# A change to a kernel

A Trainium2 kernel in raw Bass. Each change is traced through the code before it is run; then its result is given, and at the end why.

## The inputs

From the reference program:

~~~python
D_MODEL = 1024
BATCH = 1
SEQ = 1024
DEPTH = 1
POOL_WIDTH = D_MODEL // 2
POOL_WINDOWS = (2, 4, 8, 16)
POOL_GROUP = POOL_WIDTH // len(POOL_WINDOWS)
LRU_WIDTH = D_MODEL - POOL_WIDTH
LRU_HEADS = 8
LRU_HEAD_DIM = LRU_WIDTH // LRU_HEADS
CONV_WIDTH = 4
LRU_C = 8.0
MIX_WIDTH = POOL_WIDTH + LRU_WIDTH
IN_WIDTH = POOL_WIDTH + 2 * LRU_WIDTH
D_FF = ((8 * D_MODEL // 3 + 255) // 256) * 256
EPS = 1e-6
kernel_name = "hymba_pool_rglru_block"
_drawn_inputs = setup_inputs
def setup_inputs(seed: int = 0) -> dict:
    key = jax.random.key(seed)
    ks = jax.random.split(key, 24)
    f32 = jnp.float32
    def nrm(k, shape, fan_in):
        return jax.random.normal(k, shape, f32) * (fan_in ** -0.5)
    def gain(k, shape):
        return 1.0 + 0.05 * jax.random.normal(k, shape, f32)
    x = jax.random.normal(ks[0], (BATCH, SEQ, D_MODEL), f32)
    ln1_g = gain(ks[1], (DEPTH, D_MODEL))
    w_in = nrm(ks[2], (DEPTH, D_MODEL, IN_WIDTH), D_MODEL)
    pool_w = nrm(ks[3], (DEPTH, len(POOL_WINDOWS), POOL_GROUP, POOL_GROUP), POOL_GROUP)
    pool_scale = 1.0 + 0.1 * jax.random.normal(ks[4], (DEPTH, POOL_WIDTH), f32)
    conv_w = nrm(ks[5], (DEPTH, CONV_WIDTH, LRU_WIDTH), CONV_WIDTH)
    conv_b = 0.02 * jax.random.normal(ks[6], (DEPTH, LRU_WIDTH), f32)
    w_a = nrm(ks[7], (DEPTH, LRU_HEADS, LRU_HEAD_DIM, LRU_HEAD_DIM), LRU_HEAD_DIM)
    b_a = 0.02 * jax.random.normal(ks[8], (DEPTH, LRU_WIDTH), f32)
    w_i = nrm(ks[9], (DEPTH, LRU_HEADS, LRU_HEAD_DIM, LRU_HEAD_DIM), LRU_HEAD_DIM)
    b_i = 0.02 * jax.random.normal(ks[10], (DEPTH, LRU_WIDTH), f32)
    u = jax.random.uniform(ks[11], (DEPTH, LRU_WIDTH), f32, minval=0.9, maxval=0.999)
    s = u ** (1.0 / LRU_C)
    lam = jnp.log(s) - jnp.log1p(-s)
    gn_pool_g = gain(ks[12], (DEPTH, POOL_WIDTH))
    gn_lru_g = gain(ks[13], (DEPTH, LRU_WIDTH))
    w_out = nrm(ks[14], (DEPTH, MIX_WIDTH, D_MODEL), MIX_WIDTH)
    ln2_g = gain(ks[15], (DEPTH, D_MODEL))
    w_ffn_gate = nrm(ks[16], (DEPTH, D_MODEL, D_FF), D_MODEL)
    w_ffn_up = nrm(ks[17], (DEPTH, D_MODEL, D_FF), D_MODEL)
    w_ffn_down = nrm(ks[18], (DEPTH, D_FF, D_MODEL), D_FF)
    lnf_g = gain(ks[19], (D_MODEL,))
    return {"x": x, "ln1_g": ln1_g, "w_in": w_in, "pool_w": pool_w, "pool_scale": pool_scale,
            "conv_w": conv_w, "conv_b": conv_b, "w_a": w_a, "b_a": b_a, "w_i": w_i, "b_i": b_i,
            "lam": lam, "gn_pool_g": gn_pool_g, "gn_lru_g": gn_lru_g, "w_out": w_out,
            "ln2_g": ln2_g, "w_ffn_gate": w_ffn_gate, "w_ffn_up": w_ffn_up,
            "w_ffn_down": w_ffn_down, "lnf_g": lnf_g}
def setup_inputs(seed=0):
    import zlib
    import numpy as np
    out = dict(_drawn_inputs(seed))
    spreads = {}
    factors = {'b_a': 21.86, 'b_i': 8.0}
    for name, (base, spread) in spreads.items():
        noise = np.random.default_rng([zlib.crc32(name.encode()), seed]).standard_normal(out[name].shape)
        drawn = base * np.exp(spread * noise) if base else spread * noise
        out[name] = __import__('jax').numpy.asarray(drawn.astype(out[name].dtype))
    for name, factor in factors.items():
        out[name] = (out[name] * factor).astype(out[name].dtype)
    return out
~~~

## The kernel

This version passes the check below. Parts that the changes do not touch are left out, as marked.

~~~python
from contextlib import ExitStack
import concourse.bass as bass
from concourse import mybir
F32 = mybir.dt.float32
F32R = mybir.dt.float32r
ALU = mybir.AluOpType
AX = mybir.AxisListType
ACT = mybir.ActivationFunctionType
P = 128
KIB = 1024
def hymba_pool_rglru_block(nc, x, ln1_g, w_in, pool_w, pool_scale, conv_w, conv_b, w_a, b_a, w_i, b_i,
                           lam, gn_pool_g, gn_lru_g, w_out, ln2_g, w_gate, w_up, w_down, lnf_g, out):
    S, D = x.shape[1], x.shape[2]
    HALF = S // 2
    TT = S // P
    KT = D // P
    GW = pool_w.shape[1] * pool_w.shape[2]
    GT = GW // P
    TAPS = conv_w.shape[1]
    HD = w_a.shape[2]
    F = w_gate.shape[2]
    FT = F // P
    NP = FT // 2
    KH = KT // 2
# ... lines 25 to 38 left out
    with ExitStack() as ctx:
        BASE = (nc.sbuf_base + 255) // 256 * 256
        ctx.enter_context(nc.sbuf_tensor("arena", [P, 207 * 256], F32))
        def at(name, kib, shape, dt=F32):
            return nc.alloc_sbuf_tensor_at(name, shape, dt, offset=BASE + int(kib * KIB))
        h = at("h", 0, [P, TT, D])
        nT_hi = at("nT_hi", 32, [P, KT, S], F32R)
        nT_lo = at("nT_lo", 64, [P, KT, S], F32R)
# ... lines 47 to 64 left out
        ub = [at(f"ub{s}", 190.25 + 4.125 * s, [P, PAD + S]) for s in range(2)]
        wo_hi = [at("wo_hi0", 120, [P, GT, 512], F32R), at("wo_hi1", 136, [P, GT, 512], F32R), None,
# ... lines 67 to 79 stand in the diff
        xs2 = [at(f"xs2_{s}", 116 - 4 * s, [P, D]) for s in range(2)]
        raw = [at(f"raw{b}", (168.25, 152.25)[b], [P, KH, S]) for b in range(2)]
        T_lo = [at(f"T_lo{b}", (168.25, 152.25)[b], [P, KH, S], F32R) for b in range(2)]
        T_hi23 = at("T_hi23", 120, [P, KH, S], F32R)
        T_hi14 = at("T_hi14", 136, [P, KH, S], F32R)
        T_AT = {"T2": (T_hi23, 0, 1, 1), "T3": (T_hi23, 1, 0, 1), "T1": (T_hi14, 0, 0, 0), "T4": (T_hi14, 1, 1, 0)}
        gu_raw = [at(f"gu_raw{s}", 96 + 8 * s, [P, 2, KT, P]) for s in range(2)]
        RING = 4
        RING_AT = (184.25, 188.25, 192.25, 112)
        r_hi = [at(f"r_hi{s}", RING_AT[s], [P, KH, P], F32R) for s in range(RING)]
# ... lines 90 to 101 stand in the diff
        def part(base, first, tokens):
            return [base + 4 * (first + k) + 2 * tokens for k in range(KH)]
# ... lines 104 to 153 left out
        psum = [ctx.enter_context(nc.psum_tensor(f"bank{b}", [P, 512], F32)) for b in range(8)]
        pj, pg, pt = psum[0:4], psum[4:6], psum[6:8]
        def sem(name):
            return ctx.enter_context(nc.semaphore(name))
# ... lines 158 to 164 left out
        gu_in = [sem(f"gu_in{s}") for s in range(2)]
        gate_1_in = sem("gate_1_in")
        hid_out, hid_a11_out, hid_a12_out = sem("hid_out"), sem("hid_a11_out"), sem("hid_a12_out")
# ... lines 168 to 179 left out
        nlo_a_ok = sem("nlo_a_ok")
        r_lo_ok = sem("r_lo_ok")
        sq_ok = sem("sq_ok")
        sd_ok = sem("sd_ok")
        n_hi_ok = sem("n_hi_ok")
# ... lines 185 to 200 left out
        raw_ok = sem("raw_ok")
        t_hi_ok = sem("t_hi_ok")
        r_hi_ok = sem("r_hi_ok")
        m1_ok = sem("m1_ok")
        silu1_ok, silu2_ok = sem("silu1_ok"), sem("silu2_ok")
# ... lines 206 to 221 left out
        op_evac = sem("op_evac")
        nlo_b_ok = sem("nlo_b_ok")
        t_ok = sem("t_ok")
        t_lo_ok = sem("t_lo_ok")
        wsum_ok = sem("wsum_ok")
        u2_ok, u3_ok, c22_ok, c21_ok, c12_ok = (sem(n) for n in ("u2_ok", "u3_ok", "c22_ok", "c21_ok", "c12_ok"))
        hid1_ok, hid2_ok = sem("hid1_ok"), sem("hid2_ok")
# ... lines 229 to 244 left out
        poolmm_ok = sem("poolmm_ok")
# ... lines 246 to 252 stand in the diff
        VEC, row = {}, 0
# ... lines 254 to 260 left out
        def f32(ap):
            return ap.bitcast(F32)
        def heads(b):
            return slice(b * HD, (b + 1) * HD)
        def cols(c):
            return slice(c * P, (c + 1) * P)
# ... lines 267 to 272 left out
        wo_raw = w_raw[:].rearrange("p s k n -> p (s k n)").rearrange("p (k n) -> p k n", k=GT)
        OUT = [(q, m) for q in range(2) for m in range(TT)] + [(q, m) for m in range(TT) for q in (2, 3)]
        WO_ORDER = (0, 1, 3, 2)
        def y_parts(g, m):
            if g == 0:
# ... lines 278 to 325 stand in the diff
            for at_, name in ((4 + k, "T3"), (7 + k, "T2"), (3 * NP + 4 + k, "T1"), (4 * NP + 1 + k, "T4")):
# ... lines 327 to 338 left out
        D_QUAD = {"M6": (0, 1), "M2": (0, 0), "M7": (1, 1), "M5": (1, 1), "M4": (1, 0), "M3": (0, 1)}
# ... lines 340 to 380 left out
        def _(sp_q):
# ... lines 382 to 442 left out
            def load_gu(f):
                for w, view in enumerate((w_gate_v, w_up_v)):
                    sp_q.dma_start(gu_raw[f % 2][:, w], view[:, :, cols(f)]).then_inc(gu_in[f % 2], 16)
            sp_q.wait_ge(wo_hi_ok, 4)
            sp_q.wait_ge(wo_lo_ok, 4)
# ... lines 448 to 454 stand in the diff
            def store_first(p):
                sp_q.wait_ge(hid1_ok, 2 * p + 2)
                put(p, "A11", hid[0][0][:], hid_a11_out)
                put(p, "A12", hid[1][0][:], hid_a12_out)
            def store_second(p):
                sp_q.wait_ge(hid2_ok, 2 * p + 2)
                put(p, "A22", hid[1][1][:])
                sp_q.wait_ge(hsum_ok, 4 * p + 4)
                put(p, "S1", hsum["S1"][:])
                put(p, "S3", hid[0][1][:])
# ... lines 465 to 471 stand in the diff
                    store_second((f - 3) // 2)
            def load_h(s):
                sp_q.wait_ge(r_lo_ok, entry(FT - 2, "M3") + 1)
                sp_q.wait_ge(hid_a11_out, 16 * (s + 1))
                sp_q.dma_start(h_raw[s][:], hid_ops[s, 0]).then_inc(h_raw_in[s], 16)
            def load_dn(lo, hi):
                for j in range(lo, hi):
                    b, k = DN_ORDER[j]
                    kh, dh = int(b[0]) - 1, int(b[1]) - 1
# ... lines 481 to 524 left out
        def _(pool):
            steps = 0
            def step(ins):
                nonlocal steps
                steps += 1
                ins.then_inc(zeroed, 1)
                pool.wait_ge(zeroed, steps)
# ... lines 532 to 547 left out
            def add_lru_squares(g):
# ... lines 549 to 551 left out
                pool.tensor_tensor(ssum[1][:], ssum[1][:], ssq_next[:], ALU.add).then_inc(ssum_ok, 1)
# ... lines 553 to 561 stand in the diff
                pool.tensor_tensor(lo_of(n)[:], a_block(f, name), f32(hi_of(n)[:]), ALU.subtract)\
                    .then_inc(r_lo_ok, 1)
# ... lines 564 to 571 left out
                    add_lru_squares(3)
# ... lines 573 to 579 stand in the diff
                split_entry(n)
        @block.scalar
        def _(act):
# ... lines 583 to 600 left out
            def nT_hi_part(n):
                for b in range(2):
                    act.wait_ge(xT_ok, 2 * n + b + 1)
                    bank = pt_of(n)[b]
# ... lines 605 to 612 stand in the diff
                src_ = h[:, t, :] if n < TT or n >= 2 * TT else h[:, t, :].rearrange("p (a b) -> p a b", a=KH)
                act.activation(scratch, src_, ACT.Square, accum_out=ssq[:, n:n + 1]).then_inc(sq_ok, 1)
# ... lines 615 to 806 left out
            def hi_entry(n):
# ... lines 808 to 827 stand in the diff
                act.copy(hi_of(n)[:], a_block(f, name)).then_inc(r_hi_ok, 1)
# ... lines 829 to 841 left out
            def first_half_squares(m):
                act.wait_ge(op_evac, 2 * TT + 2 * m + 1)
                if m > 0:
                    act.wait_ge(sq_ok, TT + m)
                act.activation(sq_scr[:], h[:, m, 0:512], ACT.Square, accum_out=ssq_a[:, m:m + 1]).then_inc(sq_half_ok, 1)
            def second_half_squares(m):
                act.wait_ge(op_evac, 2 * TT + 2 * m + 2)
# ... lines 849 to 855 stand in the diff
                    hi_entry(4)
                if m >= 2:
                    nT_hi_part(TT + m - 2)
# ... lines 859 to 861 left out
                if 3 <= m <= 6:
# ... lines 863 to 889 stand in the diff
                act.wait_ge(t_ok, 7 + g if name == "T4" else 3 * g + {"T1": 1, "T3": 2, "T2": 3}[name])
                if tile is T_hi14:
# ... lines 892 to 916 stand in the diff
                    act.wait_ge(r_lo_ok, NE)
# ... lines 918 to 938 left out
            def split_dn(s):
# ... lines 940 to 943 left out
                elif pr in ("M1", "M3"):
                    act.wait_ge(dn_in[D_BLOCK[pr], k], 32 if pr == "M3" else 16)
                else:
                    act.wait_ge(dsum_ok, dsum_count(DSUM_OF[pr], k))
# ... lines 948 to 961 stand in the diff
                        split_h(1)
                    if f == FT - 1 and pr == "M5":
# ... lines 964 to 1044 left out
        def _(dve):
            steps = finished = 0
            def step(ins):
                nonlocal steps
                steps += 1
                ins.then_inc(dve_step, 1)
                dve.wait_ge(dve_step, steps)
# ... lines 1052 to 1234 left out
                dve.tensor_scalar(y[1][:, g, :], y[1][:, g, :], v("gn_lru", g), None, ALU.mult).then_inc(lru_y, 1)
            def split_wo(q):
# ... lines 1237 to 1244 stand in the diff
            def quadrant_matrices():
                for b in range(4):
                    dve.tensor_reduce(add_quads[:, 32 * b:32 * b + 32], ident[:].rearrange("p (q i) -> p i q", q=4),
                                      AX.X, ALU.add)
                for m in range(TT):
                    ins = dve.tensor_reduce(own[:, m], ident[:].rearrange("p (b i) -> p b i", b=4), AX.X, ALU.add)
# ... lines 1251 to 1332 left out
            for n in range(2 * TT):
# ... lines 1334 to 1345 left out
                if n == TT + 3:
# ... lines 1347 to 1364 stand in the diff
                for g in range(2):
                    s1, s2 = t_part(g, 0), t_part(g, 1)
                    dve.tensor_tensor(raw[1][:, :, s1], raw[1][:, :, s1], raw[1][:, :, s2], ALU.subtract)\
                        .then_inc(t_ok, 1)
            def t_lo(name, g):
                tile, j, b, half_ = T_AT[name]
                c = t_part(g, half_)
                dve.wait_ge(t_hi_ok, T_HI.index((name, g)) + 1)
                dve.tensor_tensor(T_lo[b][:, :, c], raw[b][:, :, c], f32(tile[:, :, t_part(g, j)]), ALU.subtract)\
                    .then_inc(t_lo_ok, 1)
            def second_variance(m):
                n = TT + m
                dve.wait_ge(sq_half_ok, m + 1)
                dve.tensor_scalar(var_a[:, m:m + 1], ssq_a[:, m:m + 1], 1.0 / D, EPS, ALU.mult, ALU.add)\
                    .then_inc(var_half_ok, 1)
                dve.wait_ge(var_half_ok, m + 1)
# ... lines 1381 to 1387 stand in the diff
                    norm_rsqrt(NB + 2 + m, TT + m - 1, TT + m)
# ... lines 1389 to 1438 stand in the diff
                dve.wait_ge(hid2_ok, 2 * p + 2)
                if p > 0:
                    dve.wait_ge(hid_out, 16 * 5 * p)
                dve.tensor_tensor(hsum["S1"][:], a21, a22, ALU.add).then_inc(hsum_ok, 1)
                dve.tensor_tensor(a21, a11, a21, ALU.subtract).then_inc(hsum_ok, 1)
                dve.wait_ge(hsum_ok, 4 * p + 1)
                dve.tensor_tensor(hsum["S2"][:], hsum["S1"][:], a11, ALU.subtract).then_inc(hsum_ok, 1)
                dve.wait_ge(hsum_ok, 4 * p + 3)
                dve.tensor_tensor(hsum["S4"][:], a12, hsum["S2"][:], ALU.subtract).then_inc(hsum_ok, 1)
# ... lines 1448 to 1451 left out
            def split_dn(s):
                i, k = s // NP, s % NP
# ... lines 1454 to 1516 stand in the diff
                if name == "T3":
                    dve.wait_ge(dn_in["22", k], 32)
                    dve.tensor_tensor(b12, b22, b12, ALU.subtract).then_inc(dsum_ok, 1)
# ... lines 1520 to 1647 left out
        def _(pe):
# ... lines 1649 to 1665 left out
            def second_transposes(t, ks):
                pe.wait_ge(xs_ok, t - 3)
                for k in ks:
                    if k >= 4 and t == 4:
                        pe.wait_ge(n_lo_ok, x_count(1, k - 3))
                    ins = pe.transpose(xt_bank(1, k)[:, cols(t - 4)], xs[t - 4][:, cols(k)], ident[:])
                    if t == TT - 1:
                        ins.then_inc(xT_ok, 1)
            def transposes(n, xs):
                pe.wait_ge(xs_ok, n - 3)
# ... lines 1676 to 1683 stand in the diff
            def project(c, i, between=()):
# ... lines 1685 to 1794 left out
            def product(bank, pairs, opens, closes):
                n = len(pairs)
                for j, (s_hi, s_lo, m_hi, m_lo) in enumerate(pairs):
                    pe.matmul(bank, s_lo, m_hi, start=(opens and j == 0), stop=False, skip_group_check=True)
                    pe.matmul(bank, s_hi, m_lo, start=False, stop=False, skip_group_check=True)
                    ins = pe.matmul(bank, s_hi, m_hi, start=False, stop=(closes and j == n - 1),
                                    skip_group_check=True)
                return ins
            def b_block(name, k):
                if name[0] == "T":
                    tile, j, b, t = T_AT[name]
                    return tile[:, k, half(j)], T_lo[b][:, k, half(t)]
                kk, t = (int(name[1]) - 1) * KH + k, int(name[2]) - 1
                return nT_hi[:, kk, half(t)], nT_lo[:, kk, half(t)]
            def weight_tile(n, k):
                return hi_of(n)[:, k], lo_of(n)[:, k]
            B_OF = {"M1": "B11", "M6": "T2", "M2": "B21", "M7": "T3", "M5": "T1", "M4": "T4", "M3": "B22"}
# ... lines 1812 to 1878 stand in the diff
            for i, pr in enumerate(PRODUCTS):
                set_ = 4 if CHAIN[pr] == 1 else 0
                for k in range(NP):
# ... lines 1882 to 1886 left out
                    for m in range(4):
                        if k == 0:
                            if pr == "M1":
                                if m == 3:
                                    pe.wait_ge(silu1_ok, FT)
                                else:
# ... lines 1893 to 1901 stand in the diff
                                pe.wait_ge(d_evac, {"M7": 0, "M5": 4, "M4": 8, "M3": 12}[pr] + m + 1)
                        ins = product(psum[set_ + m][:], [down_pair(s, m)], pr in OPENS and k == 0,
                                      pr in ("M2", "M4") and k == NP - 1)
# ... lines 1905 to 1933 left out
~~~

## The check

Each version is built for the chip and then run in the instruction-level simulator with its race detector on. The run must end, and the outputs must be finite and agree with the reference within bounds. A version can fail by a data race, a semaphore race, a deadlock, NaN or inf, wrong values, a read of memory that it has not written, or a refusal by the build. The simulator fills memory that was never written with NaN and refuses most reads of bytes that still belong to an earlier tile.

## Change 1, to the kernel above

~~~diff
--- before.py
+++ after.py
@@ -67,13 +67,14 @@
                  at("wo_hi3", 184.25, [P, GT, 512], F32R)]
         wo_lo = [at("wo_lo0", 128, [P, GT, 512], F32R), at("wo_lo1", 144, [P, GT, 512], F32R)]
         wo_hi[2] = wo_hi[0]
-        wo_lo3 = [at("wo_lo3_0", 192.25, [P, 2, 512], F32R), at("wo_lo3_1", 108, [P, 2, 512], F32R)]
+        wo_lo3 = at("wo_lo3", 192.25, [P, 2, 512], F32R)
+        wo_lo3_end = [at(f"wo_lo3_end{k}", 66 + 8 * k, [P, 512], F32R) for k in range(2)]
         y0_lo = at("y0_lo", 152.25, [P, GT, S], F32R)
         y0_hi = [at(f"y0_hi{m}", (104, 106, 112, 114)[m] if m < 4 else 32 + 2 * m, [P, GT, P], F32R)
                  for m in range(TT)]
         y1_hi = at("y1_hi", 152.25, [P, GT, S], F32R)
         y1_lo = at("y1_lo", 168.25, [P, GT, S], F32R)
-        sq_scr = at("sq_scr", 196.25, [P, 512])
+        sq_scr = at("sq_scr", 34, [P, 512])
         pw_hi, pw_lo = at("pw_hi", 200.5, [P, GT, P], F32R), at("pw_lo", 188.25, [P, GT, P], F32R)
         pd_hi = [at(f"pd_hi{p}", (164.25, 160.25, 164.25, 148.25)[p], [P, S], F32R) for p in range(GT)]
         pd_lo = [at(f"pd_lo{s}", 120 + 4 * s, [P, S], F32R) for s in range(2)]
@@ -90,12 +91,21 @@
         r_lo = [at(f"r_lo{s}", RING_AT[s] + 2, [P, KH, P], F32R) for s in range(RING)]
         e_hi = [at(f"e_hi{n}", 136 + 4 * n, [P, KH, P], F32R) for n in range(4)]
         e_lo = [at(f"e_lo{n}", 138 + 4 * n, [P, KH, P], F32R) for n in range(4)]
-        wsum = {name: at(f"wsum_{name}", 196.25 + 2 * j, [P, KH, P]) for j, name in enumerate(("S1", "S2", "S4"))}
         def blk(j):
             return 34 + 4 * j if j < 4 else 66 + 4 * (j - 4)
-        m1 = at("m1", blk(0), [P, HALF])
-        u2 = at("u2", blk(1), [P, HALF])
-        u3 = at("u3", blk(2), [P, HALF])
+        wsum_rest = {name: at(f"wsum_{name}", 196.25 + 2 * j, [P, KH, P]) for j, name in enumerate(("S1", "S2", "S4"))}
+        wsum_0 = {name: at(f"wsum0_{name}", blk(j), [P, KH, P]) for name, j in (("S1", 5), ("S2", 1), ("S4", 2))}
+        wsum_1 = {"S1": wsum_rest["S1"], "S2": at("wsum1_S2", blk(7), [P, KH, P]), "S4": at("wsum1_S4", blk(3), [P, KH, P])}
+        def wsum(f):
+            return (wsum_0, wsum_1)[f] if f < 2 else wsum_rest
+        m1_1, u2_1, u3_1 = (at(name, blk(j), [P, HALF]) for name, j in (("m1_1", 6), ("u2_1", 7), ("u3_1", 5)))
+        m1_rest, u2_rest, u3_rest = (at(name, blk(j), [P, HALF]) for name, j in (("m1", 0), ("u2", 1), ("u3", 2)))
+        def m1(f):
+            return m1_1 if f == 1 else m1_rest
+        def u2(f):
+            return u2_1 if f == 1 else u2_rest
+        def u3(f):
+            return u3_1 if f == 1 else u3_rest
         hid = [[at("hid00", 116, [P, HALF]), at("hid01", 118, [P, HALF])],
                [at("hid10", blk(3), [P, HALF]), at("hid11", blk(4), [P, HALF])]]
         hsum = {name: at(f"hsum_{name}", blk(5 + j), [P, HALF]) for j, name in enumerate(("S1", "S2", "S4"))}
@@ -246,7 +256,7 @@
         qsum_ok = sem("qsum_ok")
         ss_ok = sem("ss_ok")
         op_ok = sem("op_ok")
-        f0_ok = sem("f0_ok")
+        nlo_c_ok = sem("nlo_c_ok")
         ent_ok = sem("ent_ok")
         step_ok = sem("step_ok")
         tail_ok = sem("tail_ok")
@@ -278,48 +288,51 @@
                 return y0_hi[m][:], y0_lo[:, :, cols(m)]
             return y1_hi[:, :, cols(m)], y1_lo[:, :, cols(m)]
         def wo_low(q, k):
-            return wo_lo3[k // 2][:, k % 2] if q == 3 else wo_lo[q % 2][:, k]
+            if q == 3:
+                return wo_lo3[:, k] if k < 2 else wo_lo3_end[k - 2][:]
+            return wo_lo[q % 2][:, k]
         t2 = t2b[:]
         ig_ring = [sumA[:, PAD:], ig[:]]
         PRODUCTS = ("M1", "M6", "M2", "M7", "M5", "M4", "M3")
         A_OF = {"M1": "A11", "M6": "S2", "M2": "A12", "M7": "S3", "M5": "S1", "M4": "A22", "M3": "S4"}
         CHAIN = {"M1": 0, "M2": 0, "M6": 1, "M7": 1, "M4": 1, "M5": 2, "M3": 2}
         OPENS = ("M1", "M6", "M5")
-        M7_BANK = 7
-        SECOND = ("M1", "M2", "M6", "M7", "M5", "M4", "M3")
-        def products(f):
-            return SECOND if f == 1 else PRODUCTS
+        FIRST = ("M1", "M2", "M3", "M6", "M7", "M5", "M4")
         def entry(f, pr):
-            return 4 + 7 * (f - 1) + products(f).index(pr)
-        NE = 4 + 7 * (FT - 1)
+            return 2 * FIRST.index(pr) + f if f < 2 else 7 * f + PRODUCTS.index(pr)
+        NE = 7 * FT
         def gu_count(f):
             return 32 * (f // 2 + 1) - 16 * (f % 2)
-        ENTRIES = [(0, a) for a in ("A11", "A12", "A21", "A22")] \
-            + [(f, A_OF[pr]) for f in range(1, FT) for pr in products(f)]
+        ENTRIES = [(f, A_OF[pr]) for pr in FIRST for f in range(2)] \
+            + [(f, A_OF[pr]) for f in range(2, FT) for pr in PRODUCTS]
         T_HI = [(t, g) for t in ("T2", "T3", "T1", "T4") for g in range(2)]
         def done(n):
-            return n + 2 if n < 4 else 1 if n == 4 else n + 1
+            return n + 1
         def slot(n):
-            return 2 if n == 4 else (n - 5) % RING
+            return (n - 4) % RING
         def hi_of(n):
             return e_hi[n] if n < 4 else r_hi[slot(n)]
         def lo_of(n):
             return e_lo[n] if n < 4 else r_lo[slot(n)]
         WSUMS = ("S1", "S3", "S2", "S4")
         def wsum_count(f, name):
-            return 4 * (f - 1) + WSUMS.index(name) + 1
+            return 4 * f + WSUMS.index(name) + 1
         def a_block(f, name):
             g = gu_raw[f % 2]
-            if name in wsum:
-                return wsum[name][:]
+            if name in wsum_rest:
+                return wsum(f)[name][:]
             return {"A11": g[:, 0, 0:KH], "A12": g[:, 0, KH:KT], "A21": g[:, 1, 0:KH], "S3": g[:, 1, 0:KH],
                     "A22": g[:, 1, KH:KT]}[name]
         def chain_bank(f, c):
-            return psum[(4 if f == 1 else 3 * (f % 2)) + c]
+            return psum[(4, 2, 6)[c] + f] if f < 2 else psum[3 * (f % 2) + c]
         def product_bank(f, pr):
-            return psum[M7_BANK] if f == 1 and pr in ("M7", "M4") else chain_bank(f, CHAIN[pr])
+            return psum[f] if f < 2 and pr == "M3" else chain_bank(f, CHAIN[pr])
         def opens(f, pr):
-            return pr in OPENS or (f == 1 and pr == "M7")
+            return pr in OPENS or (f < 2 and pr == "M3")
+        def closes(f, pr):
+            return pr in ("M2", "M4", "M3") or (f < 2 and pr == "M5")
+        def norm_hi_count(m, b):
+            return 2 * TT + 2 * m + b + 1 if m < 4 else 2 * TT + 8 + m - 3
         NSTEP = 7 * NP
         DSUM_AT = {}
         for k in range(NP):
@@ -448,7 +461,6 @@
             load_gu(0)
             sp_q.wait_ge(op_ok, 2 * TT)
             sp_q.dma_start(gu_raw[1][:, 0], w_gate_v[:, :, cols(1)]).then_inc(gate_1_in, 16)
-            sp_q.wait_ge(op_ok, 4 * TT)
             sp_q.dma_start(gu_raw[1][:, 1], w_up_v[:, :, cols(1)]).then_inc(gu_in[1], 16)
             def put(p, name, src, done_=hid_out):
                 sp_q.dma_start(hid_ops[p, H_STORE.index(name)], src).then_inc(done_, 16)
@@ -465,7 +477,7 @@
                 put(p, "S2", hsum["S2"][:])
                 put(p, "S4", hsum["S4"][:])
             for f in range(2, FT):
-                sp_q.wait_ge(r_lo_ok, 4 if f == 2 else entry(f - 2, "M3") + 1)
+                sp_q.wait_ge(r_lo_ok, entry(f - 2, "M4" if f < 4 else "M3") + 1)
                 load_gu(f)
                 if f % 2 == 1 and f >= 3:
                     store_first((f - 3) // 2)
@@ -553,9 +565,14 @@
             add_lru_squares(1)
             def nT_lo_a(m):
                 pool.wait_ge(raw_ok, 2 * m + 1)
-                pool.wait_ge(n_hi_ok, 2 * (TT + m) + 1)
+                pool.wait_ge(n_hi_ok, norm_hi_count(m, 0))
                 pool.tensor_tensor(nT_lo[:, 0:KH, cols(m)], raw[0][:, :, cols(m)], f32(nT_hi[:, 0:KH, cols(m)]),
                                    ALU.subtract).then_inc(nlo_a_ok, 1)
+            def nT_lo_c(m):
+                pool.wait_ge(raw_ok, 2 * m + 2)
+                pool.wait_ge(n_hi_ok, norm_hi_count(m, 1))
+                pool.tensor_tensor(nT_lo[:, KH:KT, cols(m)], raw[1][:, :, cols(m)], f32(nT_hi[:, KH:KT, cols(m)]),
+                                   ALU.subtract).then_inc(nlo_c_ok, 1)
             def split_entry(n):
                 pool.wait_ge(r_hi_ok, n + 1)
                 f, name = ENTRIES[n]
@@ -573,7 +590,10 @@
             for m in range(TT):
                 if m == 6:
                     split_entry(4)
-                nT_lo_a(m)
+                if m < 4:
+                    nT_lo_a(m)
+                else:
+                    nT_lo_c(m)
                 if 1 <= m <= 4:
                     split_entry(m - 1)
             for n in range(5, NE):
@@ -605,8 +625,9 @@
                     if n >= TT:
                         act.copy(raw[b][:, :, cols(n % TT)], bank[:].rearrange("p (k n) -> p k n", k=4))\
                             .then_inc(raw_ok, 1)
-                    act.copy(nT_hi[:, 4 * b:4 * b + 4, cols(n % TT)],
-                             bank[:].rearrange("p (k n) -> p k n", k=4)).then_inc(n_hi_ok, 1)
+                    if n - TT < 4 or b == 1:
+                        act.copy(nT_hi[:, 4 * b:4 * b + 4, cols(n % TT)],
+                                 bank[:].rearrange("p (k n) -> p k n", k=4)).then_inc(n_hi_ok, 1)
             def squares(n, t, scratch):
                 if sq_pos(n) > 0:
                     act.wait_ge(sq_ok, sq_pos(n))
@@ -808,20 +829,15 @@
                 f, name = ENTRIES[n]
                 if name in WSUMS:
                     act.wait_ge(wsum_ok, wsum_count(f, name))
-                else:
-                    if f == 1:
-                        act.wait_ge(gate_1_in, 16)
-                    if n > 5:
-                        act.wait_ge(gu_in[f % 2], gu_count(f))
-                    elif f == 0:
-                        act.wait_ge(gu_in[0], gu_count(0))
+                elif f == 1 and name in ("A11", "A12"):
+                    act.wait_ge(gate_1_in, 16)
+                else:
+                    act.wait_ge(gu_in[f % 2], gu_count(f))
                 if n < 4:
                     act.wait_ge(op_ok, 2 * TT)
                 elif n < 7:
                     act.wait_ge(op_ok, 4 * TT)
                 elif n == 7:
-                    act.wait_ge(ent_ok, done(4))
-                elif n == 8:
                     act.wait_ge(xT_ok, 4 * TT)
                 else:
                     act.wait_ge(ent_ok, done(n - 4))
@@ -849,7 +865,7 @@
                 act.wait_ge(sq_half_ok, m + 1)
                 act.activation(sq_scr[:], h[:, m, 512:1024], ACT.Square,
                                accum_out=ssq[:, TT + m:TT + m + 1]).then_inc(sq_ok, 1)
-            for m in range(TT + 2):
+            for m in range(TT + 1):
                 if m < TT:
                     first_half_squares(m)
                 if m == TT:
@@ -863,27 +879,19 @@
                     hi_entry(m - 3)
             def silu1(f):
                 p = f // 2
-                if f == 0:
-                    act.wait_ge(f0_ok, 1)
-                    src_ = psum[0]
-                else:
-                    act.wait_ge(ent_ok, done(entry(f, "M2")))
-                    src_ = chain_bank(f, 0)
+                act.wait_ge(ent_ok, done(entry(f, "M2")))
+                if f == 1:
+                    act.wait_ge(r_lo_ok, entry(1, "M3") + 1)
                 if p > 0 and f % 2 == 0:
                     act.wait_ge(hsum_ok, 4 * (p - 1) + 3)
                     act.wait_ge(hid_a11_out, 16 * p)
                 if p > 0 and f % 2 == 1:
                     act.wait_ge(hsum_ok, 4 * p)
                     act.wait_ge(hid_a12_out, 16 * p)
-                act.activation(hid[f % 2][0][:], src_[:], ACT.Silu).then_inc(silu1_ok, 1)
+                act.activation(hid[f % 2][0][:], chain_bank(f, 0)[:], ACT.Silu).then_inc(silu1_ok, 1)
             def silu2(f):
-                if f == 0:
-                    act.wait_ge(ent_ok, done(1))
-                    src_ = psum[2]
-                else:
-                    act.wait_ge(c12_ok, f)
-                    src_ = hid[f % 2][1]
-                act.activation(hid[f % 2][1][:], src_[:], ACT.Silu).then_inc(silu2_ok, 1)
+                act.wait_ge(c12_ok, f + 1)
+                act.activation(hid[f % 2][1][:], hid[f % 2][1][:], ACT.Silu).then_inc(silu2_ok, 1)
             def t_hi(name, g):
                 tile, j, b, half_ = T_AT[name]
                 c = slice(HALF * half_ + 256 * g, HALF * half_ + 256 * g + 256)
@@ -892,25 +900,38 @@
                     act.wait_ge(ent_ok, done(3))
                 act.copy(tile[:, :, HALF * j + 256 * g:HALF * j + 256 * g + 256], raw[b][:, :, c]).then_inc(t_hi_ok, 1)
             def copy_m1(f):
-                if f >= 2:
-                    act.wait_ge(hid1_ok, f)
-                act.wait_ge(ent_ok, done(2) if f == 1 else done(entry(f, "M1")))
-                act.copy(m1[:], chain_bank(f, 0)[:]).then_inc(m1_ok, 1)
+                if f == 0:
+                    act.wait_ge(sq_ok, 2 * TT)
+                elif f >= 2:
+                    act.wait_ge(hid1_ok, 1 if f == 2 else f)
+                act.wait_ge(ent_ok, done(entry(f, "M1")))
+                act.copy(m1(f)[:], chain_bank(f, 0)[:]).then_inc(m1_ok, 1)
+            copy_m1(0)
+            copy_m1(1)
+            nT_hi_part(2 * TT - 1)
             hi_entry(5)
+            t_hi("T2", 0)
+            hi_entry(6)
             silu1(0)
-            t_hi("T2", 0)
             t_hi("T2", 1)
             t_hi("T3", 0)
             t_hi("T3", 1)
-            hi_entry(6)
-            silu2(0)
-            copy_m1(1)
+            silu1(1)
+            hi_entry(7)
             t_hi("T1", 0)
             t_hi("T1", 1)
-            hi_entry(7)
-            hi_entry(8)
+            for n in range(8, 12):
+                hi_entry(n)
             t_hi("T4", 0)
             t_hi("T4", 1)
+            hi_entry(12)
+            hi_entry(13)
+            hi_entry(14)
+            silu2(0)
+            hi_entry(15)
+            silu2(1)
+            hi_entry(16)
+            hi_entry(17)
             def load_h(s):
                 i, k = s // NP, s % NP
                 if s < STEPS:
@@ -948,14 +969,14 @@
                 if s < STEPS:
                     act.wait_ge(ent_ok, done(entry(FT - 1, "M6")) if s < EARLY else NE)
                 act.copy(d_hi[s % STEPS][:], dn[D_BLOCK[pr], k][:]).then_inc(d_hi_ok, 1)
-            for f in range(1, FT):
-                for pr in products(f):
+            for f in range(2, FT):
+                for pr in PRODUCTS:
                     n = entry(f, pr)
-                    if pr == "M1" and f >= 2:
+                    if pr == "M1":
                         copy_m1(f)
                     if pr == "M2":
                         silu1(f)
-                    if 8 < n + RING < NE:
+                    if n + RING < NE:
                         hi_entry(n + RING)
                     if f == FT - 1 and pr == "M7":
                         split_h(0)
@@ -1237,8 +1258,9 @@
                 dve.wait_ge(wo_hi_ok, WO_ORDER.index(q) + 1)
                 if q == 3:
                     dve.wait_ge(proj_ok, 2 * NC_IN)
-                    dve.tensor_tensor(wo_lo3[0][:], wo_raw[:, 0:2], f32(wo_hi[3][:, 0:2]), ALU.subtract)
-                    dve.tensor_tensor(wo_lo3[1][:], wo_raw[:, 2:4], f32(wo_hi[3][:, 2:4]), ALU.subtract)\
+                    dve.tensor_tensor(wo_lo3[:], wo_raw[:, 0:2], f32(wo_hi[3][:, 0:2]), ALU.subtract)
+                    dve.tensor_tensor(wo_lo3_end[0][:], wo_raw[:, 2], f32(wo_hi[3][:, 2]), ALU.subtract)
+                    dve.tensor_tensor(wo_lo3_end[1][:], wo_raw[:, 3], f32(wo_hi[3][:, 3]), ALU.subtract)\
                         .then_inc(wo_lo_ok, 1)
                 else:
                     dve.tensor_tensor(wo_lo[q % 2][:], wo_raw, f32(wo_hi[q][:]), ALU.subtract).then_inc(wo_lo_ok, 1)
@@ -1347,18 +1369,20 @@
                     split_wo(2)
             def nT_lo_b(m):
                 dve.wait_ge(raw_ok, 2 * m + 2)
-                dve.wait_ge(n_hi_ok, 2 * (TT + m) + 2)
+                dve.wait_ge(n_hi_ok, norm_hi_count(m, 1))
                 dve.tensor_tensor(nT_lo[:, KH:KT, cols(m)], raw[1][:, :, cols(m)], f32(nT_hi[:, KH:KT, cols(m)]),
                                   ALU.subtract).then_inc(nlo_b_ok, 1)
             def t_part(g, half_):
                 return slice(HALF * half_ + 256 * g, HALF * half_ + 256 * g + 256)
             def t_sums(g):
                 s1, s2 = t_part(g, 0), t_part(g, 1)
-                dve.wait_ge(nlo_a_ok, 6 + 2 * g)
-                dve.wait_ge(nlo_b_ok, 6 + 2 * g)
+                dve.wait_ge(raw_ok, 2 * (5 + 2 * g) + 1)
+                dve.wait_ge(nlo_a_ok, 2 * g + 2)
                 dve.tensor_tensor(raw[0][:, :, s1], raw[0][:, :, s2], raw[0][:, :, s1], ALU.subtract).then_inc(t_ok, 1)
                 dve.wait_ge(t_ok, 3 * g + 1)
+                dve.wait_ge(raw_ok, 2 * (5 + 2 * g) + 2)
                 dve.tensor_tensor(raw[0][:, :, s2], raw[1][:, :, s2], raw[0][:, :, s2], ALU.subtract).then_inc(t_ok, 1)
+                dve.wait_ge(nlo_c_ok, 2 * g + 2)
                 dve.tensor_tensor(raw[1][:, :, s2], raw[1][:, :, s2], raw[0][:, :, s1], ALU.subtract).then_inc(t_ok, 1)
             def t4_sums():
                 dve.wait_ge(t_ok, 6)
@@ -1381,7 +1405,26 @@
                 dve.wait_ge(sq_ok, n + 1)
                 dve.tensor_scalar(var[:, n:n + 1], ssq[:, n:n + 1], 1.0 / D, var_a[:, m:m + 1], ALU.mult, ALU.add)\
                     .then_inc(var_ok, 1)
-            for m in range(TT + 2):
+            def weight_sums(f, names):
+                g = gu_raw[f % 2]
+                a11, a12, a21, a22 = g[:, 0, 0:KH], g[:, 0, KH:KT], g[:, 1, 0:KH], g[:, 1, KH:KT]
+                sums = wsum(f)
+                if "S1" in names:
+                    if f == 1:
+                        dve.wait_ge(gate_1_in, 16)
+                    dve.wait_ge(gu_in[f % 2], gu_count(f))
+                    if f >= 2:
+                        dve.wait_ge(r_lo_ok, entry(f - 1, "M5") + 1)
+                    dve.tensor_tensor(sums["S1"][:], a21, a22, ALU.add).then_inc(wsum_ok, 1)
+                    dve.tensor_tensor(a21, a11, a21, ALU.subtract).then_inc(wsum_ok, 1)
+                    dve.wait_ge(wsum_ok, wsum_count(f, "S1"))
+                    dve.tensor_tensor(sums["S2"][:], sums["S1"][:], a11, ALU.subtract).then_inc(wsum_ok, 1)
+                if "S4" in names:
+                    if f >= 2:
+                        dve.wait_ge(r_lo_ok, entry(f - 1, "M3") + 1)
+                    dve.wait_ge(wsum_ok, wsum_count(f, "S2"))
+                    dve.tensor_tensor(sums["S4"][:], a12, sums["S2"][:], ALU.subtract).then_inc(wsum_ok, 1)
+            for m in range(TT + 1):
                 if m < TT:
                     add_projection(2 * TT + 2 * m)
                 if 1 <= m <= TT:
@@ -1389,50 +1432,26 @@
                     normalise(TT + m - 1)
                 if m < TT:
                     add_projection(2 * TT + 2 * m + 1)
-                if m >= 2:
+                if 2 <= m < 6:
                     nT_lo_b(m - 2)
                 if m < TT:
                     second_variance(m)
+                if m in (3, 5):
+                    weight_sums(m // 4, ("S1",))
+                if m in (4, 6):
+                    weight_sums(m // 6, ("S4",))
                 if m == TT:
                     t_sums(0)
-            def weight_sums(f, names):
-                g = gu_raw[f % 2]
-                a11, a12, a21, a22 = g[:, 0, 0:KH], g[:, 0, KH:KT], g[:, 1, 0:KH], g[:, 1, KH:KT]
-                if "S1" in names:
-                    if f == 1:
-                        dve.wait_ge(gate_1_in, 16)
-                    dve.wait_ge(gu_in[f % 2], gu_count(f))
-                    if f >= 2:
-                        dve.wait_ge(r_lo_ok, entry(f - 1, "M5") + 1)
-                    dve.tensor_tensor(wsum["S1"][:], a21, a22, ALU.add).then_inc(wsum_ok, 1)
-                    dve.tensor_tensor(a21, a11, a21, ALU.subtract).then_inc(wsum_ok, 1)
-                    dve.wait_ge(wsum_ok, wsum_count(f, "S1"))
-                    dve.tensor_tensor(wsum["S2"][:], wsum["S1"][:], a11, ALU.subtract).then_inc(wsum_ok, 1)
-                if "S4" in names:
-                    if f >= 2:
-                        dve.wait_ge(r_lo_ok, entry(f - 1, "M3") + 1)
-                    dve.wait_ge(wsum_ok, wsum_count(f, "S2"))
-                    dve.tensor_tensor(wsum["S4"][:], a12, wsum["S2"][:], ALU.subtract).then_inc(wsum_ok, 1)
             def hidden1(f):
                 dve.wait_ge(silu1_ok, f + 1)
-                if f == 0:
-                    dve.wait_ge(f0_ok, 2)
-                    up = psum[1]
-                else:
-                    dve.wait_ge(c21_ok, f)
-                    up = m1
+                dve.wait_ge(c21_ok, f + 1)
                 dst = hid[f % 2][0][:]
-                dve.tensor_tensor(dst, dst, up[:], ALU.mult).then_inc(hid1_ok, 1)
+                dve.tensor_tensor(dst, dst, m1(f)[:], ALU.mult).then_inc(hid1_ok, 1)
             def hidden2(f):
                 dve.wait_ge(silu2_ok, f + 1)
-                if f == 0:
-                    dve.wait_ge(ent_ok, done(3))
-                    up = psum[3]
-                else:
-                    dve.wait_ge(c22_ok, f)
-                    up = u3
+                dve.wait_ge(c22_ok, f + 1)
                 dst = hid[f % 2][1][:]
-                dve.tensor_tensor(dst, dst, up[:], ALU.mult).then_inc(hid2_ok, 1)
+                dve.tensor_tensor(dst, dst, u3(f)[:], ALU.mult).then_inc(hid2_ok, 1)
             def hidden_sums(p):
                 a11, a12, a21, a22 = hid[0][0][:], hid[1][0][:], hid[0][1][:], hid[1][1][:]
                 dve.wait_ge(hid1_ok, 2 * p + 2)
@@ -1454,63 +1473,77 @@
                 dve.wait_ge(d_hi_ok, s + 1)
                 dve.tensor_tensor(d_lo[s % STEPS][:], dn[D_BLOCK[PRODUCTS[i]], k][:], f32(d_hi[s % STEPS][:]),
                                   ALU.subtract).then_inc(d_lo_ok, 1)
-            t_sums(1)
-            hidden1(0)
-            t4_sums()
-            weight_sums(1, ("S1",))
-            for name, g in T_HI[0:4]:
-                t_lo(name, g)
-            hidden2(0)
-            for name, g in T_HI[4:6]:
-                t_lo(name, g)
-            for f in range(1, FT):
-                x_bank, y_bank, z_bank = (chain_bank(f, c) for c in range(3))
-                if f == 1:
-                    for name, g in T_HI[6:]:
-                        t_lo(name, g)
+            def second_sum(f):
                 dve.wait_ge(ent_ok, done(entry(f, "M6")))
-                dve.wait_ge(m1_ok, f)
-                dve.tensor_tensor(u2[:], y_bank[:], m1[:], ALU.add).then_inc(u2_ok, 1)
-                if f == 1:
-                    weight_sums(1, ("S4",))
-                elif f == 2:
-                    hidden_sums(0)
-                    weight_sums(3, ("S1",))
-                elif f + 1 < FT:
-                    weight_sums(f + 1, ("S1",))
+                dve.wait_ge(m1_ok, f + 1)
+                dve.tensor_tensor(u2(f)[:], chain_bank(f, 1)[:], m1(f)[:], ALU.add).then_inc(u2_ok, 1)
+            def third_sum(f):
                 dve.wait_ge(ent_ok, done(entry(f, "M7")))
                 if f == 1:
-                    dve.wait_ge(u2_ok, 1)
-                    dve.tensor_tensor(u3[:], psum[M7_BANK][:], u2[:], ALU.add).then_inc(u3_ok, 1)
-                else:
-                    dve.tensor_tensor(u3[:], y_bank[:], m1[:], ALU.add).then_inc(u3_ok, 1)
+                    dve.wait_ge(r_lo_ok, entry(0, "M5") + 1)
+                dve.tensor_tensor(u3(f)[:], chain_bank(f, 1)[:], m1(f)[:], ALU.add).then_inc(u3_ok, 1)
+            def up_second(f):
                 dve.wait_ge(ent_ok, done(entry(f, "M5")))
-                dve.wait_ge(u3_ok, f)
-                dve.tensor_tensor(u3[:], z_bank[:], u3[:], ALU.add).then_inc(c22_ok, 1)
-                if f == 1:
-                    weight_sums(2, ("S1",))
+                dve.wait_ge(u3_ok, f + 1)
+                dve.tensor_tensor(u3(f)[:], chain_bank(f, 2)[:], u3(f)[:], ALU.add).then_inc(c22_ok, 1)
+            def up_first(f):
+                dve.wait_ge(ent_ok, done(entry(f, "M4")))
+                dve.tensor_tensor(m1(f)[:], chain_bank(f, 1)[:], m1(f)[:], ALU.add).then_inc(c21_ok, 1)
+            def gate_second(f):
+                dst = hid[f % 2][1][:]
+                dve.wait_ge(u2_ok, f + 1)
+                if f < 2:
+                    dve.wait_ge(ent_ok, done(entry(f, "M5")))
+                    step(dve.tensor_tensor(dst, chain_bank(f, 2)[:], u2(f)[:], ALU.add))
+                    dve.tensor_tensor(dst, product_bank(f, "M3")[:], dst, ALU.add).then_inc(c12_ok, 1)
+                else:
+                    dve.wait_ge(ent_ok, done(entry(f, "M3")))
+                    dve.wait_ge(hid_out, 16 * 5 * (f // 2))
+                    dve.tensor_tensor(dst, chain_bank(f, 2)[:], u2(f)[:], ALU.add).then_inc(c12_ok, 1)
+            t_sums(1)
+            for name, g in T_HI[0:6]:
+                t_lo(name, g)
+            second_sum(0)
+            t4_sums()
+            second_sum(1)
+            for name, g in T_HI[6:]:
+                t_lo(name, g)
+            third_sum(0)
+            third_sum(1)
+            up_second(0)
+            gate_second(0)
+            weight_sums(2, ("S1",))
+            up_second(1)
+            gate_second(1)
+            hidden2(0)
+            up_first(0)
+            hidden1(0)
+            weight_sums(2, ("S4",))
+            up_first(1)
+            hidden1(1)
+            hidden2(1)
+            for f in range(2, FT):
+                second_sum(f)
+                if f == 2:
+                    hidden_sums(0)
+                if f + 1 < FT:
+                    weight_sums(f + 1, ("S1",))
+                third_sum(f)
+                up_second(f)
                 if f + 1 < FT:
                     weight_sums(f + 1, ("S4",))
                 else:
                     split_h(0)
                     split_h(1)
-                dve.wait_ge(ent_ok, done(entry(f, "M4")))
-                if f == 1:
-                    dve.tensor_tensor(m1[:], psum[M7_BANK][:], u2[:], ALU.add).then_inc(c21_ok, 1)
-                else:
-                    dve.tensor_tensor(m1[:], y_bank[:], m1[:], ALU.add).then_inc(c21_ok, 1)
+                up_first(f)
                 hidden1(f)
                 if f == FT - 1:
                     split_dn(0)
                     split_dn(1)
-                dve.wait_ge(ent_ok, done(entry(f, "M3")))
-                dve.wait_ge(u2_ok, f)
-                if f >= 2:
-                    dve.wait_ge(hid_out, 16 * 5 * (f // 2))
-                dve.tensor_tensor(hid[f % 2][1][:], z_bank[:], u2[:], ALU.add).then_inc(c12_ok, 1)
+                gate_second(f)
                 if f < FT - 1:
                     hidden2(f)
-                    if f % 2 == 1 and f > 1:
+                    if f % 2 == 1:
                         hidden_sums(f // 2)
             def down_sum(name, k):
                 b11, b12, b21, b22 = (dn[b, k][:] for b in ("11", "12", "21", "22"))
@@ -1676,8 +1709,10 @@
                 for b in range(2):
                     if n == TT:
                         pe.wait_ge(var_ok, NB + 2)
-                    if n > TT:
-                        pe.wait_ge(n_hi_ok, 2 * (n - 1) + b + 1)
+                    if n > TT + 4 and b == 0:
+                        pe.wait_ge(raw_ok, 2 * (n - 1 - TT) + 1)
+                    elif n > TT:
+                        pe.wait_ge(n_hi_ok, norm_hi_count(n - 1 - TT, b))
                     for k in range(4):
                         ins = pe.transpose(pt_of(n)[b][:, cols(k)], xs[n % 2][:, cols(4 * b + k)], ident[:])
                     ins.then_inc(xT_ok, 1)
@@ -1812,67 +1847,61 @@
             def gate_up_product(f, pr):
                 n = entry(f, pr)
                 pe.wait_ge(r_lo_ok, n + 1)
-                if pr == "M1":
-                    if f == 1:
+                if f < 2:
+                    if pr == "M1":
                         pe.wait_ge(pool_y, 2 * GT)
+                        pe.wait_ge(nlo_a_ok, 4)
+                    if pr == "M2":
+                        pe.wait_ge(nlo_b_ok, 4)
+                    if pr == "M3":
+                        pe.wait_ge(op_evac, 4 * TT)
+                        pe.wait_ge(nlo_c_ok, 4)
+                    if pr == "M5":
+                        pe.wait_ge(n_hi_ok, norm_hi_count(TT - 1, 1))
+                    if B_OF[pr][0] == "T":
+                        pe.wait_ge(t_lo_ok, 2 * ("T2", "T3", "T1", "T4").index(B_OF[pr]) + 2)
+                if pr == "M1" and f >= 2:
+                    if f == 2:
+                        pe.wait_ge(c12_ok, 1)
+                    elif f == 3:
+                        pe.wait_ge(c21_ok, 2)
                     else:
                         pe.wait_ge(silu1_ok, f - 1)
-                        if f == 3:
-                            pe.wait_ge(hid2_ok, 1)
                 if pr == "M6" and f >= 2:
                     if f == 2:
-                        pe.wait_ge(hid1_ok, 1)
+                        pe.wait_ge(c12_ok, 2)
+                    elif f == 3:
+                        pe.wait_ge(silu1_ok, 1)
+                    else:
+                        pe.wait_ge(c21_ok, f - 1)
+                if pr == "M5" and f >= 2:
+                    if f == 2:
+                        pe.wait_ge(c21_ok, 1)
                     elif f == 3:
                         pe.wait_ge(silu1_ok, 2)
                     else:
-                        pe.wait_ge(c21_ok, f - 2)
-                if pr == "M5" and f >= 2:
-                    if f == 2:
-                        pe.wait_ge(silu2_ok, 1)
-                    elif f == 3:
-                        pe.wait_ge(c21_ok, 1)
-                    else:
-                        pe.wait_ge(c12_ok, f - 2)
-                if f == 1 and pr in ("M5", "M7"):
-                    pe.wait_ge(n_hi_ok, 4 * TT)
-                if f == 1 and B_OF[pr][0] == "T":
-                    pe.wait_ge(t_lo_ok, 2 * ("T2", "T3", "T1", "T4").index(B_OF[pr]) + 2)
+                        pe.wait_ge(c12_ok, f - 1)
                 if pr == "M2":
-                    pe.wait_ge(m1_ok, f)
-                if pr == "M7" and f >= 2:
-                    pe.wait_ge(u2_ok, f)
+                    pe.wait_ge(m1_ok, f + 1)
+                if pr == "M7":
+                    pe.wait_ge(u2_ok, f + 1)
                 if pr == "M4":
-                    pe.wait_ge(u3_ok, f)
-                if pr == "M3":
-                    pe.wait_ge(c22_ok, f)
+                    pe.wait_ge(u3_ok, f + 1)
+                if pr == "M3" and f >= 2:
+                    pe.wait_ge(c22_ok, f + 1)
                 product(product_bank(f, pr)[:], [(*weight_tile(n, k), *b_block(B_OF[pr], k))
                                                  for k in range(KH)], opens(f, pr),
-                        pr in ("M2", "M4", "M3")).then_inc(ent_ok, 1)
-            for t in range(2):
-                if t == 1:
-                    gate_up_product(1, "M1")
-                pe.wait_ge(op_evac, 4 * TT - 2 + 2 * t)
-                pe.wait_ge(nlo_a_ok, 4 * (t + 1))
-                pe.wait_ge(nlo_b_ok, 4 * (t + 1))
-                for w in range(2):
-                    for kh in range(2):
-                        n = 2 * w + kh
-                        if t == 0:
-                            pe.wait_ge(r_lo_ok, n + 1)
-                            if n == 1:
-                                transposes(2 * TT - 2, xs2)
-                            if n == 3:
-                                transposes(2 * TT - 1, xs2)
-                        ins = product(psum[2 * t + w][:], [(*weight_tile(n, k), *b_block(f"B{kh + 1}{t + 1}", k))
-                                                           for k in range(KH)], kh == 0, kh == 1)
-                        if t == 1:
-                            ins.then_inc(ent_ok, 1)
-                    if t == 0:
-                        ins.then_inc(f0_ok, 1)
-            for f in range(1, FT):
-                for pr in products(f):
-                    if (f, pr) != (1, "M1"):
-                        gate_up_product(f, pr)
+                        closes(f, pr)).then_inc(ent_ok, 1)
+            transposes(2 * TT - 2, xs2)
+            gate_up_product(0, "M1")
+            gate_up_product(1, "M1")
+            transposes(2 * TT - 1, xs2)
+            for pr in FIRST[1:]:
+                for f in range(2):
+                    gate_up_product(f, pr)
+            for f in range(2, FT):
+                for pr in PRODUCTS:
+                    gate_up_product(f, pr)
             def down_pair(s, m):
                 j = s % STEPS
                 return h_hi[j][:, cols(m)], h_lo[j][:, cols(m)], d_hi[j][:], d_lo[j][:]
@@ -1893,9 +1922,9 @@
                                     pe.wait_ge(hid2_ok, FT - 1)
                             if pr == "M6" and m < 2:
                                 if m == 0:
-                                    pe.wait_ge(c21_ok, FT - 1)
+                                    pe.wait_ge(c21_ok, FT)
                                 else:
-                                    pe.wait_ge(c12_ok, FT - 1)
+                                    pe.wait_ge(c12_ok, FT)
                             if pr == "M2":
                                 pe.wait_ge(keep_ok, 3 * (m + 1))
                             if pr in ("M7", "M5", "M4", "M3"):
~~~

### Trace

**Step 1. Hunks in order.**
- Addresses: `wo_lo3` splits into 192.25 plus `wo_lo3_end` at 66 and 74. `sq_scr` moves to 34.
- - `wsum`, `m1`, `u2`, `u3` become per-f tiles in `blk(0..7)`, except those of `wsum_rest`, which stay at 196.25 and up.
- Semaphore `f0_ok` goes and `nlo_c_ok` arrives.
- `FIRST`, `entry`, `ENTRIES`, `slot`, `chain_bank`, `closes`, `norm_hi_count`: f = 0 and 1 now both run the seven products, interleaved.
- SP: the up half of `gu_raw[1]` loads without `op_ok 4*TT`.
- Pool: `nT_lo_a` for m < 4, `nT_lo_c` for m ≥ 4.
- Scalar: no low-half `nT_hi` copy for m ≥ 4; new order of entries, silu and `t_hi`.
- Vector: new `t_sums` waits, weight sums inside the projection loop, new order of `t_lo`, `t4_sums` and the sums.
- PE: new waits and order; the down phase waits on `FT` instead of `FT - 1`.

**Step 2. Address map.** `nT_hi` tile kk starts at 32+4kk, its second token half at 34+4kk. So `blk(0..3)` = 34, 38, 42, 46 and `blk(4..7)` = 66, 70, 74, 78 are the hi and lo of B12. `B_OF` names no B12, and the scalar guard `n - TT < 4 or b == 1` stops writing it. `sq_scr` at 34..36 meets `m1_rest` at 34; `copy_m1(0)` waits `sq_ok, 2 * TT`. `wo_lo3_end[1]` at 74 meets `m1_1`; `copy_m1(1)` waits for M1(1), issued after the output projections, and matmuls complete in program order as the Trainium skill's TensorE page says. Tenants of 66..76 from the left-out lines are not visible. Footprint does not grow.

**Step 3. Entries and counts.** Entries: 0,1 = A11; 2,3 = A12; 4,5 = S4; 6,7 = S2; 8,9 = S3; 10,11 = S1; 12,13 = A22; 14 = (2, A11). The length is 14 + 7*20 = 154 = `NE` with FT = 22. PE issues in the same order, so `done(n) = n + 1` holds. Slots: 4→0, 5→1, 6→2, 7→3 (112, under `xs2_1`, guarded by `xT_ok, 4 * TT`), 8→0 after `ent_ok` 5. `norm_hi_count(7, 1)` = 16+8+4 = 28, and the copies total 16+8+4 = 28. Weight sums give 1,2,3 (m=3), 4 (m=4), 5,6,7 (m=5), 8 (m=6), matching `4 * f + index + 1`.

**Step 4. Tiles sharing a `blk`.** u2(0) overwrites `wsum0_S2` after M6(0), which needed `r_lo_ok` 7. u3(1) at `blk(5)` overwrites `wsum0_S1`; the line `dve.wait_ge(r_lo_ok, entry(0, "M5") + 1)` waits for 11, its last reader. `silu1(1)` writes `blk(3)` over `wsum1_S4` and waits for 6, which is entry 5. All closed.

**Step 5. PSUM.** M1/M2 use banks 4,5; M6/M7/M4 use 2,3; M5 uses 6,7; M3 uses 0,1. M3 waits `op_evac, 4 * TT`, which also precedes M6 in PE order. M5 waits for 28 copies before taking the transpose banks. Reuse: M1(2) in bank 0 waits `c12_ok` 1; M6(2) in bank 1 waits 2; M5(2) in bank 2 waits `c21_ok` 1; M1(3) in bank 3 waits 2; M6(3) and M5(3) in banks 4 and 5 wait `silu1_ok` 1 and 2; M1(4), M6(4), M5(4) wait for 3 of each. Down-phase bank 4 waits `c21_ok, FT`. Each names the last reader. Every f < 2 group opens its own bank, so no `first_mm` clears another's partial sum.

**Step 6. Up half of `gu_raw[1]` at 108..112.** Could this DMA overwrite live bytes? `wo_lo3_1` left that range, y0_hi tiles sit at 104, 106, 112 and 114, and SP still waits `wo_lo_ok` 4 and `op_ok` 16. No visible reader remains.

**Step 7. Progress.** Scalar: `copy_m1(0)`, `copy_m1(1)` need M1(0), M1(1), which wait for `pool_y`, `nlo_a_ok` 4 and the first entries. `nT_hi_part(15)` follows the transposes placed after M1(1). Entry 10 waits `ent_ok` 7, hence M6(0), hence `t_lo_ok` 2; T2, T3 and T1 were split to hi earlier on Scalar. T4 hi waits for `t4_sums`, which follows `second_sum(0)`, needing M6(0) alone. Entry 14 needs `load_gu(2)` after `r_lo_ok` 13, already passed. `silu2(0)` needs M5(0). No cycle appears.

**Step 8. `t_sums` reads.** For g = 0, s1 is tokens 0..255 (m = 0,1) and s2 is 512..767 (m = 4,5). The first subtract waits `raw_ok` 11 and `nlo_a_ok` 2, the second `raw_ok` 12, and the overwrite of `raw[1]` s2 waits `nlo_c_ok` 2, i.e. m = 4 and 5. For g = 1: 15, 4, 16, 4. Results: raw[0] s1 = T1 = B12−B11, raw[0] s2 = T3 = B22−B12, raw[1] s2 = T2 = B22−T1. Correct.

**Step 9. Who reads T2 afterwards?** `t4_sums` computes `raw[1][:, :, s1] - raw[1][:, :, s2]`, so it needs full T2 in raw[1] s2. In the old order `t4_sums()` ran before any `t_lo`. Now:
`t_sums(1)`, then `for name, g in T_HI[0:6]: t_lo(name, g)`, then `second_sum(0)`, then `t4_sums()`.
`T_HI[0:2]` is (T2, 0) and (T2, 1). `T_AT["T2"]` = (T_hi23, 0, 1, 1), so b = 1 and half 1. `t_lo` writes `T_lo[1][:, :, c]` with c = `t_part(g, 1)`, exactly s2. `T_lo[1]` and `raw[1]` are both `at(..., 152.25, [P, KH, S])`, the same bytes. The in-place write leaves T2 − T2_hi there, only the rounding residue.
So `t4_sums` yields B21 − residue ≈ B21 instead of B21 − T2.

**Step 10. Race or wrong value?** Could the detector see the T2_lo write and the T4 read as unordered? `second_sum(0)` stands between and waits `ent_ok` 7, M6(0). PE's M6(0) waits `t_lo_ok` 2, met by both T2 splits since they are the first two increments. The write is therefore complete and ordered before the read; `t4_sums` reads written, finite bytes.

**Step 11. Effect.** T4 hi and lo are copied from this wrong tile, and M4 multiplies A22 by it for every f. `up_first` puts it in c21, the first-half up branch multiplied in `hidden1`. The error is A22·T2, as large as the activations, across the FFN of tokens 0..511. T2 itself stays right in M6 because its hi part was copied earlier.

**Step 12. Weighing.** Slots, banks, counts and reuse waits close on visible lines. The certain fault on every schedule is `t4_sums` reading T2 after its in-place replacement by the low part. It is ordered, finite and large. The forecast is wrong values; a smaller chance stays with a race through tenants in unseen lines.

Verdict before the run: it gives wrong values (chance of passing: 4 in 100).

### Result

The version read memory that it had not written, or went out of bounds.

~~~text
RuntimeError: Attempt to read data for sbuf tensor raw1_110 (id: 68) accessed memory that's potentially conflicting with
  - T_lo1_112 (line 43, 
~~~

## Trying a fix

Step 9 found it: `t4_sums` reads T2 after `t_lo` has replaced it. The message, cut inside its second line, refuses a read of `raw1_110` conflicting with `T_lo1_112`, the `raw[1]` and `T_lo[1]` that share 152.25. The read must precede those in-place writes.

~~~diff
--- before.py
+++ after.py
@@ -1502,8 +1502,8 @@
                     dve.tensor_tensor(dst, chain_bank(f, 2)[:], u2(f)[:], ALU.add).then_inc(c12_ok, 1)
             t_sums(1)
+            t4_sums()
             for name, g in T_HI[0:6]:
                 t_lo(name, g)
             second_sum(0)
-            t4_sums()
             second_sum(1)
             for name, g in T_HI[6:]:
~~~

`t4_sums` now reads full T2 right after `t_sums(1)`, before any `T_lo[1]` write. Its wait for `t_ok` 6 is already supplied, and `t_ok` 7 and 8 still release T4's high copies, so no count changes and no cycle appears. Its destination, the first token half of `raw[1]`, was last read by `nT_lo_b`, earlier on Vector. The change's other moves closed on the printed lines; the remaining risk is a second fault among tenants in left-out lines. Chance of passing: 85 in 100.

The patched version passed the check.

The pass confirms that forming T4 before the T2 low split cures the fault; by the code, that order also keeps T4 right on a chip, where the patched version was not run. It gives up one part of the change: `t4_sums()` no longer stands after `second_sum(0)`, so the low splits and `second_sum(0)` follow it in Vector's order. No second fault showed in the left-out lines.

## Why change 1 failed

The rule comes from the check: the simulator refuses most reads of bytes that still belong to an earlier tile, so bytes last written under one name may mostly not be read under the other, as here, however well the two accesses are ordered. Before the change, `t4_sums()` stood ahead of every `t_lo`, which protected the read.

By the code, a chip would be harmed too, with T4 near B21 as step 9 works out; that result is not run.

The trace in hindsight. Step 9 found the cause and the right pair of tiles. Step 10 was right that the pair is ordered, and its "`t4_sums` reads written, finite bytes" is true of the memory, but it stopped short there: it never asked whether the bytes were being read under the name that last wrote them. The check says that the simulator "refuses most reads of bytes that still belong to an earlier tile", and the two `at(...)` lines give one place two names, so the run stops before any output is compared. Steps 11 and 12 then described the numerical effect, which holds by the code, and ranked it first although the refused read is met earlier.

The other numbers recount correctly: `NE` 154, 28 high copies, `r_lo_ok` 11 and 6. The race left open in step 12 did not appear in either run; the patched version ran to the end and passed.

To carry over. When a reordering moves a read past an in-place write made through a second tensor name at the same address, check which name last wrote the bytes: this simulator refuses most such reads, before wrong values can reach an output.
